# A change to a kernel

A Trainium2 kernel in Tile for eight cores. Each change is traced through the code before it is run; then its result is given, and at the end why.

## The inputs

From the reference program:

~~~python
D_MODEL = 1024
BATCH = 1
SEQ = 512
DEPTH = 1
EPS = 1e-5
GLA_HEADS = 4
GLA_DK = 128
GLA_DV = 256
GLA_RANK = 16
GLA_TAU = 16.0
GLA_CHUNK = 64
GLA_QK_DIM = GLA_HEADS * GLA_DK
GLA_V_DIM = GLA_HEADS * GLA_DV
SSD_DINNER = 2 * D_MODEL
SSD_HEADDIM = 64
SSD_HEADS = SSD_DINNER // SSD_HEADDIM
SSD_GROUPS = 4
SSD_HPG = SSD_HEADS // SSD_GROUPS
SSD_STATE = 128
SSD_CONV = 4
SSD_CONV_PAD = (1, 2)
SSD_CHUNK = 64
SSD_BC_DIM = SSD_GROUPS * SSD_STATE
SSD_CONV_DIM = SSD_DINNER + 2 * SSD_BC_DIM
N_EXPERTS = 32
TOP_K = 4
D_FF = D_MODEL
SWIGLU_LIMIT = 7.0
SWIGLU_ALPHA = 1.702
MOE_BLOCK = 128
IN_WIDTHS = (GLA_QK_DIM, GLA_QK_DIM, GLA_V_DIM, GLA_V_DIM, GLA_RANK, GLA_RANK,
             SSD_DINNER, SSD_CONV_DIM, 2 * SSD_HEADS, D_MODEL, D_MODEL)
D_IN_PROJ = sum(IN_WIDTHS)
kernel_name = 'hybrid_gla_ssd_moe_block'
_drawn_inputs = setup_float32
def setup_float32(seed: int = 0) -> dict:
    key = jax.random.key(0)
    ks = iter(jax.random.split(key, 32))
    nrm = lambda shape, scale: jax.random.normal(next(ks), shape, jnp.float32) * scale
    gain = lambda shape: 1.0 + nrm(shape, 0.02)
    L = DEPTH
    u = jax.random.uniform(next(ks), (2, L, SSD_HEADS), jnp.float32)
    dt0 = jnp.exp(u * (math.log(0.1) - math.log(0.001)) + math.log(0.001))
    dt_bias = dt0 + jnp.log(-jnp.expm1(-dt0))
    a_log = jnp.log(jax.random.uniform(next(ks), (2, L, SSD_HEADS), jnp.float32, 1.0, 16.0))
    return {
        'x': nrm((BATCH, SEQ, D_MODEL), 1.0),
        'norm_mix_g': gain((L, D_MODEL)),
        'w_in': nrm((L, D_MODEL, D_IN_PROJ), D_MODEL ** -0.5),
        'gla_fw2_f': nrm((L, GLA_RANK, GLA_QK_DIM), GLA_RANK ** -0.5),
        'gla_fb_f': nrm((L, GLA_QK_DIM), 0.1),
        'gla_fw2_b': nrm((L, GLA_RANK, GLA_QK_DIM), GLA_RANK ** -0.5),
        'gla_fb_b': nrm((L, GLA_QK_DIM), 0.1),
        'gla_norm_g': gain((L, GLA_DV)),
        'conv_w': nrm((L, SSD_CONV, SSD_CONV_DIM), SSD_CONV ** -0.5),
        'conv_b': nrm((L, SSD_CONV_DIM), 0.02),
        'dt_bias_f': dt_bias[0],
        'dt_bias_b': dt_bias[1],
        'a_log_f': a_log[0],
        'a_log_b': a_log[1],
        'ssd_d': 1.0 + nrm((L, SSD_HEADS), 0.1),
        'ssd_norm_g': gain((L, SSD_DINNER)),
        'w_up_gla': nrm((L, GLA_V_DIM, D_MODEL), GLA_V_DIM ** -0.5),
        'w_up_ssd': nrm((L, SSD_DINNER, D_MODEL), SSD_DINNER ** -0.5),
        'w_out': nrm((L, D_MODEL, D_MODEL), D_MODEL ** -0.5),
        'norm_ffn_g': gain((L, D_MODEL)),
        'w_router': nrm((L, D_MODEL, N_EXPERTS), D_MODEL ** -0.5),
        'b_router': nrm((L, N_EXPERTS), 0.01),
        'w1': nrm((L, N_EXPERTS, D_MODEL, 2 * D_FF), D_MODEL ** -0.5),
        'b1': nrm((L, N_EXPERTS, 2 * D_FF), 0.01),
        'w2': nrm((L, N_EXPERTS, D_FF, D_MODEL), D_FF ** -0.5),
        'b2': nrm((L, N_EXPERTS, D_MODEL), 0.01),
        'norm_final_g': gain((D_MODEL,)),
    }
def setup_float32(seed=0):
    import zlib
    import numpy as np
    out = dict(_drawn_inputs(seed))
    spreads = {}
    factors = {'gla_norm_g': 2.956, 'b1': 8.0, 'b2': 8.0, 'norm_final_g': 2.845}
    for name, (base, spread) in spreads.items():
        noise = np.random.default_rng([zlib.crc32(name.encode()), seed]).standard_normal(out[name].shape)
        drawn = base * np.exp(spread * noise) if base else spread * noise
        out[name] = jnp.asarray(drawn.astype(out[name].dtype))
    for name, factor in factors.items():
        out[name] = (out[name] * factor).astype(out[name].dtype)
    return out
def setup_inputs():
    return {k: jnp.asarray(v).astype(jnp.bfloat16) for k, v in setup_float32(0).items()}
~~~

## The kernel

This version passes the check below. Parts that the changes do not touch are left out, as marked.

~~~python
import numpy as np
import ml_dtypes
import concourse.bass as bass
from concourse import mybir
ACT = mybir.ActivationFunctionType
ALU = mybir.AluOpType
BF = mybir.dt.bfloat16
F32 = mybir.dt.float32
HF = mybir.dt.float16
EPS = 1e-5
EXT = 16384
CAP = 128
GROUPS = [list(range(8))]
C8 = ("core_a", "core_b", "hbm")
C4 = ("core_a", "core_b")
def input_shard_spec():
    return {
        "gla_fw2_f": (None, None, C4),
        "gla_fw2_b": (None, None, C4),
        "gla_fb_f": (None, C4),
        "gla_fb_b": (None, C4),
        "dt_bias_f": (None, C8),
# ... lines 23 to 62 left out
def kernel(tc, ins, outs):
# ... lines 64 to 75 left out
    with st:
# ... lines 77 to 80 left out
        def pst(shape=(128, 512), dt=F32):
            return ps.tile(list(shape), dt, tag="ps", name="ps")
        def after(later, earlier):
            tc.add_manual_dep(later.ins, earlier.ins.name, mybir.DependencyInfo(mybir.DependencyClass.NoSync, mybir.DependencyReason.DATA), reason="issue order")
        class Reg:
            def __init__(self, base, size):
                self.cur, self.end = base, base + size
            def tile(self, shape, dt, name, **kw):
                n = int(np.prod(shape[1:])) * (4 if dt == F32 else 2)
                o = self.cur
                self.cur = o + (n + 31) // 32 * 32
                assert self.cur <= self.end, (name, self.cur, self.end)
                return ov.tile(shape, dt, name=name, offset=o)
            def ring(self, shape, dt, name, bufs):
                return [self.tile(shape, dt, name + str(i)) for i in range(bufs)]
        SL = 16384
        def slot(i, n=1):
            return Reg(i * SL, n * SL)
        def chunk_src(e, nm):
            if nm == "c":
                w = ins["w2"][0, e].rearrange("(j k p) c -> j p k c", p=128, j=2)
                return [w[j] for j in range(2)]
            m = "ab".index(nm)
            w = ins["w1"][0, e].rearrange("(k p) (j m c) -> j m p k c", p=128, j=2, m=2)
            return [w[j, m] for j in range(2)]
        def chunk_dst(t, nm, j):
            return t[:, j * 4 : j * 4 + 4, :] if nm == "c" else t[:, :, j * 512 : (j + 1) * 512]
        order = [(0, "a"), (0, "b"), (1, "a"), (0, "c"), (1, "b"), (2, "a"), (1, "c"), (2, "b"), (3, "a"), (2, "c"), (3, "b"), (3, "c")]
        wt = {}
        def load_chunk(i, sl, gate=None):
            e, nm = order[i]
            t = slot(sl).tile([128, 8, 1024], BF, name="wc%d" % i)
            if gate is not None:
                g.tensor_copy(out=t[0:1, 0:8:4, 0:1000:600][:, :, 0:1] if nm == "c" else t[0:1, 0:1, 0:1024:512].rearrange("p k c -> p c k"), in_=gate)
            for j, src in enumerate(chunk_src(e, nm)):
                nc.sync.dma_start(out=chunk_dst(t, nm, j), in_=src)
            wt[e, nm] = t
        cb = cp.tile([128, 2048], BF, name="cb")
        cf = cp.tile([128, 168], F32, name="cf")
        identh = cp.tile([128, 128], HF, name="identh")
        nhalf = cp.tile([128, 4], F32, name="nhalf")
        g.memset(nhalf[:], -0.5)
        ncap = cp.tile([128, 1], F32, name="ncap")
        g.memset(ncap[:], -float(CAP))
        epsc = cp.tile([128, 1], F32, name="epsc")
        g.memset(epsc[:], EPS)
        rA = slot(2)
        x_sb = rA.tile([128, 4, 1024], BF, name="x_sb")
        xn = rA.tile([128, 4, 1024], HF, name="xn")
# ... lines 130 to 137 left out
        w_ld = rW.tile([128, 8, 40], BF, name="w_ld")
# ... lines 139 to 141 left out
        colb = cp.tile([128, 80], BF, name="colb")
        cols = cp.tile([128, 80], F32, name="cols")
        g.memset(colb[:], 0.0)
        cpos = [0]
        def col(src, n=1, parts=slice(0, 128), at=None):
            o = cpos[0] if at is None else at
            if at is None:
                cpos[0] += n
            g.dma_start(out=colb[parts, o : o + n], in_=src)
            return cols[:, o : o + n]
        p1 = lambda a: a.rearrange("(p o) -> p o", o=1)
        gmix = col(ins["norm_mix_g"][0].rearrange("(k p) -> p k", p=128), 8)
        i_g8 = v.tensor_copy(out=cols[:, 0:8], in_=colb[:, 0:8])
        def rsq(dst, src, n, eps, parts=128):
            v.tensor_scalar(out=dst, in0=src, scalar1=n, scalar2=eps, op0=ALU.mult, op1=ALU.add)
            w = dst.shape[-1]
            g.tensor_tensor(out=dst, in0=dst, in1=nhalf[0:parts, 0:w], op=ALU.pow)
        ss = ap.tile([128, 4], F32, name="ss")
        rstd = ap.tile([128, 4], F32, name="rstd")
        xnT = rX.tile([128, 8, 512], HF, name="xnT")
        junk = rW.tile([128, 1024], BF, name="junk")
        junk2 = rW.tile([128, 1024], BF, name="junk2")
# ... lines 164 to 181 left out
        o_ = cpos[0]
# ... lines 183 to 190 left out
        fw2 = cp.tile([32, 2, 128], BF, name="fw2")
# ... lines 192 to 196 left out
        ident = cb[:, 0:128]
# ... lines 198 to 203 left out
        def load_w(name, off, n):
            t = rW.tile([128, 8, n], BF, name=name)
            nc.sync.dma_start(out=t[:], in_=win[0, :, bass.ds(off, n)].rearrange("(kt p) c -> p kt c", p=128))
            return t
# ... lines 208 to 217 left out
        after(v.tensor_copy(out=cols[:, 8:12], in_=colb[:, 8:12]), i_xt)
# ... lines 219 to 225 left out
        cbx = cp.tile([1, 256], BF, name="cbx")
# ... lines 227 to 234 left out
        gfn = col(ins["norm_ffn_g"][0].rearrange("(k p) -> p k", p=128), 8)
        c3 = cpos[0]
        wr_b = cp.tile([128, 8, 32], BF, name="wr_b")
        g.dma_start(out=wr_b[:], in_=ins["w_router"][0].rearrange("(k p) c -> p k c", p=128))
        br_bc = cp.tile([64, 32], BF, name="br_bc")
        g.dma_start(out=br_bc[:], in_=ins["b_router"][0:1, :].partition_broadcast(64))
        x_own = cp.tile([64, 1024], BF, name="x_own")
        for q in range(4):
            g.dma_start(out=x_own[q * 16 : (q + 1) * 16, :], in_=ins["x"][0, bass.ds(pid * 16 + q * 128, 16), :])
        b2_sb = cp.tile([32, 1024], BF, name="b2_sb")
# ... lines 245 to 248 left out
        def projT(w, c0=0, n=128):
            p_ = pst()
            for k in range(8):
                pe.matmul(p_[0:n, :], lhsT=w[:, k, c0 : c0 + n], rhs=xnT[:, k, :], start=(k == 0), stop=(k == 7))
            return p_
        with tc.manual_schedule(engines={mybir.EngineType.PE}):
            p_ld = projT(w_ld, 0, 40)
            lrT = ap.tile([32, 512], HF, name="lrT")
            v.tensor_copy(out=lrT[:], in_=p_ld[0:32, :])
            R8 = slice(32, 40)
            ea = ap.tile([128, 1], F32, name="ea")
            s.activation(out=ea[R8, :], in_=dts[R8, 1:2], func=ACT.Exp)
            rw = rS.tile([128, 7, 512], F32, name="rw")
            LA, A_, B_, T1, T2, T3, DT = range(7)
            PC, T4 = T1, T2
            tinyc = ap.tile([128, 1], F32, name="tinyc")
            g.memset(tinyc[:], 1e-18)
            onec = ap.tile([128, 1], F32, name="onec")
            v.memset(onec[:], 1.0)
            def R(k):
                return rw[R8, k, :]
# ... lines 270 to 280 left out
            PA = ap.tile([128, 512], BF, name="PA")
            PB = ap.tile([128, 512], BF, name="PB")
# ... lines 283 to 293 left out
            rf = ap.tile([128, 12], F32, name="rf")
# ... lines 295 to 300 left out
            bd = ap.tile([128, 8, 4], F32, name="bd")
# ... lines 302 to 305 left out
            def silu2(dst, p_):
                th = th_r[thc[0] % 2]
                thc[0] += 1
                w = p_.shape[-1]
                acts.append(s.activation(out=th[:, 0:w], in_=p_, func=ACT.Tanh, scale=0.5))
                v.scalar_tensor_tensor(out=dst, in0=th[:, 0:w], scalar=1.0, in1=p_, op0=ALU.add, op1=ALU.mult)
            q_ps = projT(w_q)
            qT = ap.tile([128, 512], HF, name="qT")
            s.activation(out=qT[:], in_=q_ps[:], func=ACT.Copy, scale=128.0 ** -0.5)
            k_ps = projT(w_k)
            kT = ap.tile([128, 512], HF, name="kT")
            v.tensor_copy(out=kT[:], in_=k_ps[:])
            gw = rX.tile([128, 4, 512], F32, name="gw")
            bc_ = ap.tile([128, 2, 2, 8], F32, name="bc_")
# ... lines 320 to 339 left out
            xp = ap.tile([128, 4, 516], HF, name="xp")
            dg = ap.tile([128, 4, 4, 128], BF, name="dg")
# ... lines 342 to 356 left out
            v_sb = ap.tile([128, 4, 128], HF, name="v_sb")
            v.tensor_copy(out=v_sb[:].rearrange("p t c -> p (t c)"), in_=v_ps[:])
            pl = cp.tile([128, 4, 512], HF, name="pl")
# ... lines 360 to 365 left out
            onesf = ap.tile([128, 128], F32, name="onesf")
            v.memset(onesf[:], 1.0)
            pe.matmul(p_r[:, 0:32], lhsT=onesf[R8, :], rhs=bd[R8].rearrange("p r i -> p (r i)"), start=True, stop=True)
            arefB = ap.tile([128, 8, 4], F32, name="arefB")
# ... lines 370 to 375 left out
            alT = ap.tile([128, 4, 8], F32, name="alT")
            beT = ap.tile([128, 4, 4, 8], F32, name="beT")
# ... lines 378 to 389 left out
            zs = ap.tile([128, 4, 256], HF, name="zs")
# ... lines 391 to 397 left out
            w_us = slot(3, 2).tile([128, 16, 1024], BF, name="w_us")
            w_ug = slot(5).tile([128, 8, 1024], BF, name="w_ug")
            w_o = slot(6).tile([128, 8, 1024], BF, name="w_o")
# ... lines 401 to 407 left out
            BC = ap.tile([128, 2, 512], HF, name="BC")
            xb_ = ap.tile([128, 512], F32, name="xb_")
# ... lines 410 to 415 left out
            xs2 = ap.tile([128, 4, 256], HF, name="xs2")
# ... lines 417 to 440 left out
            CBs = ap.tile([128, 4, 512], HF, name="CBs")
# ... lines 442 to 448 left out
            ld = ap.tile([128, 2, 512], F32, name="ld")
            rG = Reg(ap.cur, 10752)
            qd = ap.tile([128, 2, 512], BF, name="qd")
            kd = ap.tile([128, 2, 512], BF, name="kd")
            qo = ap.tile([128, 2, 3, 128], HF, name="qo")
            ko = ap.tile([128, 2, 768], HF, name="ko")
            kofs = {}
            for d in range(2):
                L = cum[d]
# ... lines 458 to 465 left out
                for n in range(3):
                    I = n + 1 if d == 0 else n
                    bl = slice(I * 128, (I + 1) * 128)
                    s.activation(out=qo[:, d, n, :], in_=L[:, bl], func=ACT.Exp, scale=sq, bias=bc_[:, d, pq, 4 + n : 5 + n])
                    lo, hi = (0, 128 * I) if d == 0 else (128 * (I + 1), 512)
                    i_es = s.activation(out=ko[:, d, off : off + hi - lo], in_=L[:, lo:hi], func=ACT.Exp, scale=-sq, bias=bc_[:, d, 1 - pq, 4 + n : 5 + n])
                    v.tensor_tensor(out=ko[:, d, off : off + hi - lo], in0=kT[:, lo:hi], in1=ko[:, d, off : off + hi - lo], op=ALU.mult)
                    kofs[d, I] = off - lo
                    off += hi - lo
                q0 = 128 if d == 0 else 0
                v.tensor_tensor(out=qo[:, d].rearrange("p n i -> p (n i)"), in0=qT[:, q0 : q0 + 384], in1=qo[:, d].rearrange("p n i -> p (n i)"), op=ALU.mult)
            h4 = lambda a: a.rearrange("p j (h c) -> p j h c", h=4)
            xbt = ap.tile([128, 2, 6, 256], BF, name="xbt")
            xofs = {}
            for d in range(2):
                off = 0
                for n in range(3):
                    I = n + 1 if d == 0 else n
                    lo, hi = (0, I) if d == 0 else (I + 1, 4)
                    for J in range(lo, hi):
                        (v if (J + n) % 2 == 0 else g).tensor_tensor(
                            out=xbt[:, d, off + J - lo, :].rearrange("p (h c) -> p h c", h=4),
                            in0=xs2[:, J, :].rearrange("p (h c) -> p h c", h=4),
                            in1=beT[:, I, J, d * 4 : d * 4 + 4].unsqueeze(2).to_broadcast([128, 4, 64]),
                            op=ALU.mult,
                        )
                    xofs[d, I] = off - lo
                    off += hi - lo
            Dx = ap.tile([128, 4, 4, 64], BF, name="Dx")
            dbf = ap.tile([128, 4], F32, name="dbf")
            after(v.tensor_scalar(out=dbf[:], in0=dbc[:], scalar1=0.5, scalar2=None, op0=ALU.mult), i_dt)
            for t in range(4):
                g.tensor_tensor(out=Dx[:, t], in0=xs2[:, t, :].rearrange("p (h c) -> p h c", h=4), in1=dbf[:].unsqueeze(2).to_broadcast([128, 4, 64]), op=ALU.mult)
            Wd = rC.tile([128, 4, 512], BF, name="Wd")
            for h in range(4):
                for I in range(4):
                    v.tensor_tensor(out=Wd[:, h, I * 128 : I * 128 + 128], in0=es_r[2 * h][:, I * 128 : I * 128 + 128], in1=CBs[:, I, I * 128 : I * 128 + 128], op=ALU.mult)
            ya_r = ap.ring([128, 2, 4, 64], F32, "ya", 2)
            y1_r = rC.ring([128, 256], F32, "y1", 2)
            y2h = rC.tile([128, 4, 256], HF, name="y2h")
            for I in range(4):
                yd = pst((128, 256))
                for h in range(4):
                    pe.matmul(yd[:, h * 64 : (h + 1) * 64], lhsT=Wd[:, h, I * 128 : (I + 1) * 128], rhs=xs2[:, I, h * 64 : (h + 1) * 64], start=(h == 0), stop=False)
                yo = pst()
                ds_ = [d for d in range(2) if (I > 0 if d == 0 else I < 3)]
                for d in ds_:
                    lo, hi = (0, I) if d == 0 else (I + 1, 4)
                    for J in range(lo, hi):
                        pe.matmul(yo[:, d * 256 : (d + 1) * 256], lhsT=CBs[:, J, I * 128 : (I + 1) * 128], rhs=xbt[:, d, xofs[d, I] + J, :], start=(J == lo), stop=(J == hi - 1))
                ya, y1 = ya_r[I % 2], y1_r[I % 2]
                pe.matmul(yd[:], lhsT=ident, rhs=Dx[:, I].rearrange("p h c -> p (h c)"), start=False, stop=True)
                d0, d1 = ds_[0], ds_[-1] + 1
                v.tensor_tensor(
                    out=ya[:, d0:d1],
                    in0=yo[:, d0 * 256 : d1 * 256].rearrange("p (d h c) -> p d h c", d=d1 - d0, h=4),
                    in1=alT[:, I, d0 * 4 : d1 * 4].rearrange("p (d h) -> p d h", h=4).unsqueeze(3).to_broadcast([128, d1 - d0, 4, 64]),
                    op=ALU.mult,
                )
# ... lines 525 to 529 left out
            xoT = cp.tile([128, 512], BF, name="xoT")
            p_ = pst((128, 512), BF)
            for k in range(8):
                pe.transpose(p_[:, k * 64 : (k + 1) * 64], x_own[:, k * 128 : (k + 1) * 128], ident[0:64, 0:64])
            v.tensor_copy(out=xoT[:], in_=p_[:])
            b1r = cp.tile([64, 128], BF, name="b1r")
            g.dma_start(out=b1r[:], in_=ins["b1"][0].rearrange("e (f p) -> (e f) p", p=128))
            b1c = cp.tile([128, 4, 16], F32, name="b1c")
            p_ = pst((128, 512), BF)
            pe.transpose(p_[:, 0:64], b1r[:], ident[0:64, 0:64])
            v.tensor_copy(out=b1c[:].rearrange("p e f -> p (e f)"), in_=p_[:, 0:64])
            v.tensor_scalar(out=b1c[:, :, 8:16], in0=b1c[:, :, 8:16], scalar1=1.0, scalar2=None, op0=ALU.add)
            wr = cp.tile([128, 8, 32], F32, name="wr")
            after(v.tensor_tensor(out=wr[:], in0=wr_b[:], in1=gfn.unsqueeze(2).to_broadcast([128, 8, 32]), op=ALU.mult), i_dt)
            yT = cp.tile([128, 2, 512], HF, name="yT")
            for c in range(2):
                p_ = pst((128, 512), HF)
                for I in range(4):
                    pe.transpose(p_[:, I * 128 : (I + 1) * 128], y2h[:, I, c * 128 : (c + 1) * 128], identh[:])
                if c == 0:
                    s.copy(out=yT[:, c, :], in_=p_[:])
                else:
                    v.tensor_copy(out=yT[:, c, :], in_=p_[:])
            yx = cp.tile([128, 8, 2, 64], HF, name="yx")
# ... lines 554 to 558 left out
            S_sb = ap.tile([128, 4, 512], HF, name="S_sb")
            df = [pst(), pst()]
            for d in range(2):
                for I in range(4):
                    bl = slice(I * 128, (I + 1) * 128)
                    pe.matmul(df[d][:, bl], lhsT=kd[:, d, bl], rhs=qd[:, d, bl], start=True, stop=True)
            dm = ap.tile([128, 2, 512], HF, name="dm")
            for d, m in ((0, maskf), (1, maskb)):
                v.tensor_tensor(out=r4(dm[:, d]), in0=r4(df[d][:]), in1=m.unsqueeze(1).to_broadcast([128, 4, 128]), op=ALU.mult)
            for J in range(4):
                p_ = pst()
                for I in range(4):
                    bl = slice(I * 128, (I + 1) * 128)
                    if I == J:
                        continue
                    d = 0 if I > J else 1
                    n = I - 1 if d == 0 else I
                    o = kofs[d, I] + J * 128
                    pe.matmul(p_[:, bl], lhsT=ko[:, d, o : o + 128], rhs=qo[:, d, n, :], start=True, stop=True)
                if J > 0:
                    s.copy(out=S_sb[:, J, 0 : J * 128], in_=p_[:, 0 : J * 128])
                if J < 3:
                    v.tensor_copy(out=S_sb[:, J, (J + 1) * 128 :], in_=p_[:, (J + 1) * 128 :])
                bl = slice(J * 128, (J + 1) * 128)
                v.tensor_tensor(out=S_sb[:, J, bl], in0=dm[:, 0, bl], in1=dm[:, 1, bl], op=ALU.add)
            o_ps = pst()
            for J in range(4):
                pe.matmul(o_ps[:], lhsT=v_sb[:, J, :], rhs=S_sb[:, J, :], start=(J == 0), stop=(J == 3))
            s.copy(out=pl[:, 3, :], in_=o_ps[:])
            plx = cp.tile([128, 8, 4, 64], HF, name="plx")
            with tc.collective(replica_groups=GROUPS, shared_outs=[plx[:]], sems=1) as cc:
                inc = 0
                for c in range(4):
                    inc += cc.remote_dma_broadcast_einops(plx[:, :, c, :], pl[:, c, :], remote_sem=cc.sems[0], rearrange="R P (q S p) -> S P R (q p)", sizes=dict(q=4, p=16))
                cc.wait_inc(cc.sems[0], inc, acquire=[plx[:]])
        bp = Reg(8 * SL, 3 * SL + EXT)
        bq = Reg(10 * SL, SL + EXT)
        def norm_rst(sq, n, scale, name):
            p_ = pst()
            for i in range(n):
                pe.matmul(p_[:, 0:256], lhsT=ones, rhs=sq[:, :, i, :], start=(i == 0), stop=(i == n - 1))
            r_ = rG.tile([128, 256], F32, name=name)
            i_ = s.activation(out=r_[:], in_=p_[:, 0:256], func=ACT.Ln, scale=scale, bias=epsc[:, 0:1])
            after(i_, i_pl)
            s.activation(out=r_[:], in_=r_[:], func=ACT.Exp, scale=-0.5)
            return r_
        i_pl = s.preload_act_table_set("natural_log_exp_and_others")
        for a_ in acts + [i_es, i_tn]:
            after(i_pl, a_)
        sqy = bq.tile([128, 1024], BF, name="sqy")
        s.activation(out=sqy[:], in_=yx[:].rearrange("p r c t -> p (r c t)"), func=ACT.Square)
        rsy = norm_rst(sqy[:].rearrange("p (g h t) -> p g h t", g=4, h=4), 4, 0.25 / 512, "rsy")
        yg = bq.tile([128, 16, 64], F32, name="yg")
        yg16 = bq.tile([128, 16, 64], HF, name="yg16")
        v.tensor_tensor(out=yg[:], in0=yx[:].rearrange("p r c t -> p (r c) t"), in1=sng.unsqueeze(2).to_broadcast([128, 16, 64]), op=ALU.mult)
        v.tensor_tensor(out=yg16[:].rearrange("p (g h) t -> p g h t", h=4), in0=yg[:].rearrange("p (g h) t -> p g h t", h=4), in1=rsy[:].rearrange("p (g t) -> p g t", g=4).unsqueeze(2).to_broadcast([128, 4, 4, 64]), op=ALU.mult)
        load_chunk(3, 7, gate=yx[0:1, 0, 0:2, 0:1])
        pp = pst()
# ... lines 617 to 619 left out
        sqo = rG.tile([128, 512], BF, name="sqo")
# ... lines 621 to 624 left out
        og = rG.tile([128, 8, 64], F32, name="og")
        og16 = rG.tile([128, 8, 64], HF, name="og16")
        v.tensor_tensor(out=og[:], in0=o_in, in1=plx[:, :, 2, :], op=ALU.mult)
        v.tensor_tensor(out=og[:].rearrange("p (g h) t -> p g h t", h=2), in0=og[:].rearrange("p (g h) t -> p g h t", h=2), in1=gng.unsqueeze(1).unsqueeze(3).to_broadcast([128, 4, 2, 64]), op=ALU.mult)
        v.tensor_tensor(out=og16[:].rearrange("p (g h) t -> p g h t", h=2), in0=og[:].rearrange("p (g h) t -> p g h t", h=2), in1=rso[:].rearrange("p (g t) -> p g t", g=4).unsqueeze(2).to_broadcast([128, 4, 2, 64]), op=ALU.mult)
        pg = pst()
        for m in range(8):
            for k in range(8):
                pe.matmul(pg[:, m * 64 : (m + 1) * 64], lhsT=w_ug[:, k, m * 128 : (m + 1) * 128], rhs=og16[:, k, :], start=(k == 0), stop=(k == 7))
        m1 = rG.tile([128, 8, 64], F32, name="m1")
        v.scalar_tensor_tensor(out=m1[:], in0=plx[:, :, 0, :], scalar=1.0, in1=g8(pg[:]), op0=ALU.add, op1=ALU.mult)
        m2 = bq.tile([128, 8, 64], F32, name="m2")
        mx = bp.tile([128, 8, 64], HF, name="mx")
# ... lines 638 to 641 left out
        gfin_bc = bp.tile([64, 1024], BF, name="gfin_bc")
# ... lines 643 to 647 left out
        hT = bq.tile([128, 8, 64], F32, name="hT")
        hTf = hT[:].rearrange("p k t -> p (k t)")
        v.scalar_tensor_tensor(out=hTf, in0=p_h[:], scalar=0.5, in1=xoT[:], op0=ALU.mult, op1=ALU.add)
        sqh = bq.tile([128, 8, 64], BF, name="sqh")
# ... lines 652 to 660 left out
        hs = bp.tile([64, 8], F32, name="hs")
        s.activation(out=hs[:, 0:1], in_=p_l[0:64, 32:33], func=ACT.Ln, scale=1.0 / 1024, bias=epsc[0:64, 0:1])
        s.activation(out=hs[:, 1:2], in_=hs[:, 0:1], func=ACT.Exp, scale=-0.5)
        pay = bp.tile([64, 1024], HF, name="pay")
        s.activation(out=pay[:, 0:512], in_=p_t[0][0:64, :], func=ACT.Copy, scale=hs[:, 1:2])
        v.tensor_scalar(out=pay[:, 512:1024], in0=p_t[1][0:64, :], scalar1=hs[:, 1:2], scalar2=None, op0=ALU.mult)
        lg = bq.tile([64, 32], F32, name="lg")
        v.scalar_tensor_tensor(out=lg[:], in0=p_l[0:64, 0:32], scalar=hs[:, 1:2], in1=br_bc[:], op0=ALU.mult, op1=ALU.add)
        m8 = bp.tile([64, 8], F32, name="m8")
        v.max(out=m8[:], in_=lg[:])
        nmx = bp.tile([64, 1], F32, name="nmx")
        v.tensor_scalar(out=nmx[:], in0=m8[:, 0:1], scalar1=-1.0, scalar2=None, op0=ALU.mult)
        el = bq.tile([64, 32], F32, name="el")
        s.activation(out=el[:], in_=lg[:], func=ACT.Exp, bias=nmx[:, 0:1])
        v.scalar_tensor_tensor(out=el[:], in0=lg[:], scalar=m8[:, 3:4], in1=el[:], op0=ALU.is_ge, op1=ALU.mult, accum_out=hs[:, 2:3])
        v.reciprocal(out=hs[:, 3:4], in_=hs[:, 2:3])
        payg = bp.tile([64, 32], HF, name="payg")
        v.tensor_scalar(out=payg[:], in0=el[:], scalar1=hs[:, 3:4], scalar2=None, op0=ALU.mult)
        rE = Reg(bp.cur, 8192)
        ev = bp.tile([128, 4, 1024], HF, name="ev")
        eg = bp.tile([128, 4, 32], HF, name="eg")
        with tc.collective(replica_groups=GROUPS, shared_outs=[ev[:], eg[:]], sems=2) as cc:
            inc = cc.remote_dma_broadcast_einops(ev[:], pay[:], remote_sem=cc.sems[0], repeat="R (q p) f -> S (R p) q f", sizes=dict(q=4))
            inc2 = cc.remote_dma_broadcast_einops(eg[:], payg[:], remote_sem=cc.sems[1], repeat="R (q p) f -> S (R p) q f", sizes=dict(q=4))
            cc.wait_inc(cc.sems[1], inc2, acquire=[eg[:]])
            cc.wait_inc(cc.sems[0], inc, acquire=[ev[:]])
        h = bp.tile([64, 1024], F32, name="h")
        s.copy(out=h[:, 0:512], in_=p_t[0][0:64, :])
        v.tensor_copy(out=h[:, 512:1024], in_=p_t[1][0:64, :])
        p_ = pst((128, 512), HF)
        pe.transpose(p_[0:32, 0:64], payg[:], identh[0:64, 0:64])
        gT = bp.tile([32, 64], HF, name="gT")
        s.copy(out=gT[:], in_=p_[0:32, 0:64])
        Gl = bp.tile([128, 4, 4], HF, name="Gl")
        v.tensor_copy(out=Gl[:], in_=eg[:, :, bass.ds(pidv * 4, 4)])
        M = bp.tile([128, 4, 4], HF, name="M")
# ... lines 697 to 700 left out
        Mf = M[:].rearrange("p q e -> p (q e)")
        pe.matmul(p_p[:, 0:16], lhsT=upper, rhs=Mf, start=True, stop=False)
        for q in range(3):
            pe.matmul(p_p[:, (q + 1) * 4 : 16], lhsT=ones, rhs=M[:, q : q + 1, :].to_broadcast([128, 3 - q, 4]), start=False, stop=(q == 2))
        pm = bp.tile([128, 16], F32, name="pm")
        v.scalar_tensor_tensor(out=pm[:], in0=p_p[:, 0:16], scalar=1.0, in1=Mf, op0=ALU.add, op1=ALU.mult)
        P = bp.tile([128, 4, 4, 128], HF, name="P")
        xg = bp.tile([128, 8, 512], BF, name="xg")
        gs = bp.tile([128, 4], F32, name="gs")
        PT = bp.tile([128, 4, 512], HF, name="PT")
        act_r = bp.ring([128, 8, 128], HF, "act", 2)
        gt_r = bp.ring([128, 512], F32, "gt", 2)
        ln_r = bp.ring([128, 512], HF, "ln", 2)
        tht_r = bp.ring([128, 512], HF, "tht", 2)
        Yg = bp.tile([128, 4, 1024], HF, name="Yg")
        for m in range(2):
            g.memset(gt_r[m][:], 0.0)
            g.memset(ln_r[m][:], 0.0)
        p_n = pst()
        for q in range(4):
            pe.matmul(p_n[:, 0:4], lhsT=ones, rhs=M[:, q, :], start=(q == 0), stop=(q == 3))
        cnt4 = bp.tile([128, 4], mybir.dt.int32, name="cnt4")
        v.tensor_scalar(out=cnt4[:], in0=p_n[:, 0:4], scalar1=1.0, scalar2=float(CAP), op0=ALU.max, op1=ALU.min)
        def build_P(e):
            for q in range(4):
                v.tensor_scalar(out=P[:, q, e, :], in0=iota1, scalar1=pm[:, q * 4 + e : q * 4 + e + 1], scalar2=None, op0=ALU.is_equal)
        regs = {}
        def load_lengths(eng, e):
            n = eng.value_load(cnt4[0:1, e : e + 1], min_val=1, max_val=CAP)
            r = eng.shape_register(e)
            regs[eng, e] = (r, eng.move_shape([r], [[(1, n)]]))
        def gather(e):
            p_x = [pst(), pst()]
            for k in range(8):
                for q in range(4):
                    pe.matmul(p_x[k // 4][:, (k % 4) * 128 : (k % 4) * 128 + 128], lhsT=ev[:, q, k * 128 : (k + 1) * 128], rhs=P[:, q, e, :], start=(q == 0), stop=(q == 3))
            se = slice(e * 128, (e + 1) * 128)
            v.tensor_tensor(out=xg[:, 0:4, se], in0=p_x[0][:].rearrange("p (k s) -> p k s", k=4), in1=gfn[:, 0:4].unsqueeze(2).to_broadcast([128, 4, 128]), op=ALU.mult)
            for k in range(4, 8):
                s.activation(out=xg[:, k, se], in_=p_x[1][:, (k - 4) * 128 : (k - 3) * 128], func=ACT.Copy, scale=gfn[:, k : k + 1])
        def gates():
            p_g = pst()
            for e in range(4):
                for q in range(4):
                    pe.matmul(p_g[:, e : e + 1], lhsT=P[:, q, e, :], rhs=Gl[:, q, e : e + 1], start=(q == 0), stop=(q == 3))
            v.tensor_scalar(out=gs[:], in0=p_g[:, 0:4], scalar1=0.5, scalar2=None, op0=ALU.mult)
        def transpose_P(e):
            p_ = pst((128, 512), HF)
            for q in range(4):
                pe.transpose(p_[:, q * 128 : (q + 1) * 128], P[:, q, e, :], identh[:])
            s.copy(out=PT[:, e, :], in_=p_[:])
        def first(e, m, w, dyn):
            act = act_r[e % 2]
            def sh(eng, a):
                return a.shape_from_register(regs[eng, e][0]) if dyn else a
            def order_(i, eng):
                if dyn:
                    after(i, regs[eng, e][1])
            pgt, pln = pst(), pst()
            for j, p_ in ((0, pgt), (1, pln)):
                for f in range(4):
                    c = j * 512 + f * 128
                    for k in range(8):
                        order_(pe.matmul(sh(pe, p_[:, f * 128 : (f + 1) * 128]), lhsT=w[:, k, c : c + 128], rhs=sh(pe, xg[:, k, e * 128 : (e + 1) * 128]), start=(k == 0), stop=(k == 7)), pe)
            gt, ln, th = gt_r[m], ln_r[m], tht_r[m]
            for f in range(4):
                fb = slice(f * 128, (f + 1) * 128)
                order_(v.tensor_scalar(out=sh(v, gt[:, fb]), in0=sh(v, pgt[:, fb]), scalar1=b1c[:, e, m * 4 + f : m * 4 + f + 1], scalar2=7.0, op0=ALU.add, op1=ALU.min), v)
            s.activation(out=th[:], in_=gt[:], func=ACT.Tanh, scale=0.851)
            for f in range(4):
                fb = slice(f * 128, (f + 1) * 128)
                order_(v.tensor_scalar(out=sh(v, ln[:, fb]), in0=sh(v, pln[:, fb]), scalar1=b1c[:, e, 8 + m * 4 + f : 9 + m * 4 + f], scalar2=8.0, op0=ALU.add, op1=ALU.min), v)
            v.scalar_tensor_tensor(out=gt[:], in0=th[:], scalar=1.0, in1=gt[:], op0=ALU.add, op1=ALU.mult)
            v.scalar_tensor_tensor(out=act[:, m * 4 : m * 4 + 4, :].rearrange("p f s -> p (f s)"), in0=ln[:], scalar=-6.0, in1=gt[:], op0=ALU.max, op1=ALU.mult)
        def second(e, wc):
            for n in range(2):
                p_ = pst()
                for f in range(8):
                    pe.matmul(p_[:], lhsT=act_r[e % 2][:, f, :], rhs=wc[:, f, n * 512 : (n + 1) * 512], start=(f == 0), stop=(f == 7))
                s.activation(out=Yg[:, e, n * 512 : (n + 1) * 512], in_=p_[:], func=ACT.Copy, scale=gs[:, e : e + 1])
        def combine(p_, n, q, es):
            for e in es:
                pe.matmul(p_[:], lhsT=PT[:, e, q * 128 : (q + 1) * 128], rhs=Yg[:, e, n * 512 : (n + 1) * 512], start=(e == 0), stop=(e == 3))
            return p_
        Ma = bq.tile([128, 4, 32], HF, name="Ma")
        g.tensor_scalar(out=Ma[:], in0=eg[:], scalar1=0.0, scalar2=None, op0=ALU.is_gt)
        p_c = pst()
        for q in range(4):
            pe.matmul(p_c[:, 0:32], lhsT=ones, rhs=Ma[:, q, :], start=(q == 0), stop=(q == 3))
        cnt = bp.tile([128, 33], F32, name="cnt")
        cnti = bp.tile([128, 2], mybir.dt.int32, name="cnti")
        s.activation(out=cnt[:, 0:32], in_=p_c[:, 0:32], func=ACT.Relu, bias=ncap[:, 0:1], accum_out=cnt[:, 32:33])
        s.copy(out=cnti[:, 0:1], in_=cnt[:, 32:33])
        for e in range(4):
            build_P(e)
        w_ = lambda e, nm: wt[e, nm]
        h2 = h
        tail = Reg(3 * SL, 3 * SL)
        part = [tail.tile([128, 4, 512], HF, "part%d" % n) for n in range(2)]
        rv = [tail.tile([64, 512], HF, "rv%d" % n) for n in range(2)]
        fin = [tail.tile([64, 512], F32, "fin%d" % n) for n in range(2)]
        fg = [tail.tile([64, 512], F32, "fg%d" % n) for n in range(2)]
        fo = [tail.tile([64, 512], BF, "fo%d" % n) for n in range(2)]
        jk = [tail.tile([64, 512], BF, "jkk%d" % n) for n in range(2)]
        fall = [tail.tile([128, 4, 512], BF, "fall%d" % n) for n in range(2)]
        def put(n, q, p_):
            if q % 2 == 0:
                v.tensor_copy(out=part[n][:, q, :], in_=p_[:])
            else:
                s.copy(out=part[n][:, q, :], in_=p_[:])
        with tc.manual_schedule(engines={mybir.EngineType.PE}):
            load_lengths(pe, 0)
            load_lengths(v, 0)
            gather(0)
            for e in range(1, 4):
                load_lengths(pe, e)
                load_lengths(v, e)
            first(0, 0, w_(0, "a"), True)
            load_chunk(8, 0)
            gather(1)
            first(0, 1, w_(0, "b"), True)
            load_chunk(9, 1)
            gates()
            first(1, 0, w_(1, "a"), True)
            load_chunk(10, 2)
            transpose_P(0)
            second(0, w_(0, "c"))
            load_chunk(11, 7)
            gather(2)
            first(1, 1, w_(1, "b"), True)
            transpose_P(1)
            first(2, 0, w_(2, "a"), True)
            second(1, w_(1, "c"))
            gather(3)
            first(2, 1, w_(2, "b"), True)
            transpose_P(2)
            transpose_P(3)
            for n in range(2):
                nb = slice(n * 512, (n + 1) * 512)
                p_ = pst()
                pe.matmul(p_[0:64, :], lhsT=gT[:], rhs=b2_sb[:, nb], start=True, stop=True)
                v.tensor_tensor(out=h2[:, nb], in0=p_[0:64, :], in1=h[:, nb], op=ALU.add)
            first(3, 0, w_(3, "a"), True)
            second(2, w_(2, "c"))
            first(3, 1, w_(3, "b"), True)
            acc = [combine(pst(), 0, q, range(3)) for q in range(4)]
            second(3, w_(3, "c"))
            for q in range(4):
                put(0, q, combine(acc[q], 0, q, [3]))
            for q in range(4):
                put(1, q, combine(pst(), 1, q, range(4)))
        def reduce_scatter(dst, src, n):
            with tc.collective(replica_groups=GROUPS, shared_ins=[src[:]], shared_outs=[dst[:]], sems=1, stream=n) as cc:
                inc = cc.remote_dma_broadcast_einops(dst[:], src[:], remote_sem=cc.sems[0], reduce="R (S p) q f -> S (q p) f", op=ALU.add, sizes=dict(q=4))
                cc.wait_inc(cc.sems[0], inc, acquire=[dst[:]])
# ... lines 856 to 858 left out
        ow = [slot(i).tile([128, 8, 1024], BF, name="ow%d" % i) for i in range(3)]
        rvo = [tail.tile([64, 512], HF, "rvo%d" % n) for n in range(2)]
        parto = [tail.tile([128, 4, 512], HF, "parto%d" % n) for n in range(2)]
        with tc.If(nover > 0):
            for n in range(2):
                g.memset(parto[n][:], 0.0)
            with tc.For_i(0, 512 // CAP - 1):
# ... lines 866 to 868 left out
                gates()
                for e in range(4):
                    transpose_P(e)
                    for nm, t in zip("abc", ow):
                        for j, src in enumerate(chunk_src(e, nm)):
                            nc.sync.dma_start(out=chunk_dst(t, nm, j), in_=src)
                    gather(e)
                    for m in range(2):
                        first(e, m, ow[m], False)
                    second(e, ow[2])
                for n in range(2):
                    for q in range(4):
                        p_ = combine(pst(), n, q, range(4))
                        v.tensor_tensor(out=parto[n][:, q, :], in0=parto[n][:, q, :], in1=p_[:], op=ALU.add)
            for n in range(2):
                nb = slice(n * 512, (n + 1) * 512)
                reduce_scatter(rvo[n], parto[n], n)
                v.tensor_tensor(out=h2[:, nb], in0=rvo[n][:], in1=h2[:, nb], op=ALU.add)
        for n in range(2):
            nb = slice(n * 512, (n + 1) * 512)
            v.tensor_tensor(out=fin[n][:], in0=rv[n][:], in1=h2[:, nb], op=ALU.add)
            s.activation(out=jk[n][:], in_=fin[n][:], func=ACT.Square, accum_out=hs[:, 4 + n : 5 + n])
            if n == 1:
                v.tensor_tensor(out=hs[:, 6:7], in0=hs[:, 4:5], in1=hs[:, 5:6], op=ALU.add)
                rsq(hs[:, 6:7], hs[:, 6:7], 1.0 / 1024, EPS, 64)
            v.tensor_tensor(out=fg[n][:], in0=fin[n][:], in1=gfin_bc[:, nb], op=ALU.mult)
        v.tensor_scalar(out=fo[0][:], in0=fg[0][:], scalar1=hs[:, 6:7], scalar2=None, op0=ALU.mult)
        s.activation(out=fo[1][:], in_=fg[1][:], func=ACT.Copy, scale=hs[:, 6:7])
        with tc.collective(replica_groups=GROUPS, shared_outs=[fall[0][:], fall[1][:]], sems=2) as cc:
            incs = [cc.remote_dma_broadcast_einops(fall[n][:], fo[n][:], remote_sem=cc.sems[n], repeat="R (q p) f -> S (R p) q f", sizes=dict(q=4)) for n in range(2)]
            for n in range(2):
                cc.wait_inc(cc.sems[n], incs[n], acquire=[fall[n][:]])
        for n in range(2):
            for q2 in range(2):
                (nc.sync if q2 == 0 else nc.scalar).dma_start(
                    out=out[0, q2 * 256 : (q2 + 1) * 256, n * 512 : (n + 1) * 512].rearrange("(q p) f -> p q f", p=128),
                    in_=fall[n][:, q2 * 2 : q2 * 2 + 2, :],
                )
~~~

## The check

Each version is built for the chip and then run in the instruction-level simulator with its race detector on. The run must end, and the outputs must be finite and agree with the reference within bounds. A version can fail by a data race, a semaphore race, a deadlock, NaN or inf, wrong values, a read of memory that it has not written, or a refusal by the build. The simulator fills memory that was never written with NaN and refuses most reads of bytes that still belong to an earlier tile. Tile gives a tile its slot at its first write; tiles of one tag take their slots in the order in which the code first writes them, while other ready work may be reordered; a deadlock over slots is found when the kernel is built.

## Change 1, to the kernel above

~~~diff
--- before.py
+++ after.py
@@ -704,15 +704,17 @@
             pe.matmul(p_p[:, (q + 1) * 4 : 16], lhsT=ones, rhs=M[:, q : q + 1, :].to_broadcast([128, 3 - q, 4]), start=False, stop=(q == 2))
         pm = bp.tile([128, 16], F32, name="pm")
         v.scalar_tensor_tensor(out=pm[:], in0=p_p[:, 0:16], scalar=1.0, in1=Mf, op0=ALU.add, op1=ALU.mult)
-        P = bp.tile([128, 4, 4, 128], HF, name="P")
+        P = bp.tile([128, 4, 4, 128], BF, name="P")
         xg = bp.tile([128, 8, 512], BF, name="xg")
         gs = bp.tile([128, 4], F32, name="gs")
-        PT = bp.tile([128, 4, 512], HF, name="PT")
-        act_r = bp.ring([128, 8, 128], HF, "act", 2)
+        PT = bp.tile([128, 4, 512], BF, name="PT")
+        act_r = bp.ring([128, 8, 128], BF, "act", 2)
         gt_r = bp.ring([128, 512], F32, "gt", 2)
         ln_r = bp.ring([128, 512], HF, "ln", 2)
         tht_r = bp.ring([128, 512], HF, "tht", 2)
         Yg = bp.tile([128, 4, 1024], HF, name="Yg")
+        yt = pl[:, 0:2, :].rearrange("p a (c s) -> p (a c) s", s=128)
+        g.memset(pl[:, 0:2, :], 0.0)
         for m in range(2):
             g.memset(gt_r[m][:], 0.0)
             g.memset(ln_r[m][:], 0.0)
@@ -729,11 +731,16 @@
             n = eng.value_load(cnt4[0:1, e : e + 1], min_val=1, max_val=CAP)
             r = eng.shape_register(e)
             regs[eng, e] = (r, eng.move_shape([r], [[(1, n)]]))
-        def gather(e):
+        def sh(eng, e, a):
+            return a.shape_from_register(regs[eng, e][0])
+        def gather(e, dyn=True):
             p_x = [pst(), pst()]
             for k in range(8):
                 for q in range(4):
-                    pe.matmul(p_x[k // 4][:, (k % 4) * 128 : (k % 4) * 128 + 128], lhsT=ev[:, q, k * 128 : (k + 1) * 128], rhs=P[:, q, e, :], start=(q == 0), stop=(q == 3))
+                    o_, i_ = p_x[k // 4][:, (k % 4) * 128 : (k % 4) * 128 + 128], P[:, q, e, :]
+                    m_ = pe.matmul(sh(pe, e, o_) if dyn else o_, lhsT=ev[:, q, k * 128 : (k + 1) * 128], rhs=sh(pe, e, i_) if dyn else i_, start=(q == 0), stop=(q == 3))
+                    if dyn:
+                        after(m_, regs[pe, e][1])
             se = slice(e * 128, (e + 1) * 128)
             v.tensor_tensor(out=xg[:, 0:4, se], in0=p_x[0][:].rearrange("p (k s) -> p k s", k=4), in1=gfn[:, 0:4].unsqueeze(2).to_broadcast([128, 4, 128]), op=ALU.mult)
             for k in range(4, 8):
@@ -745,13 +752,13 @@
                     pe.matmul(p_g[:, e : e + 1], lhsT=P[:, q, e, :], rhs=Gl[:, q, e : e + 1], start=(q == 0), stop=(q == 3))
             v.tensor_scalar(out=gs[:], in0=p_g[:, 0:4], scalar1=0.5, scalar2=None, op0=ALU.mult)
         def transpose_P(e):
-            p_ = pst((128, 512), HF)
+            p_ = pst((128, 512), BF)
             for q in range(4):
-                pe.transpose(p_[:, q * 128 : (q + 1) * 128], P[:, q, e, :], identh[:])
+                pe.transpose(p_[:, q * 128 : (q + 1) * 128], P[:, q, e, :], ident)
             s.copy(out=PT[:, e, :], in_=p_[:])
         def first(e, m, w, dyn):
             act = act_r[e % 2]
-            def sh(eng, a):
+            def sd(eng, a):
                 return a.shape_from_register(regs[eng, e][0]) if dyn else a
             def order_(i, eng):
                 if dyn:
@@ -761,15 +768,15 @@
                 for f in range(4):
                     c = j * 512 + f * 128
                     for k in range(8):
-                        order_(pe.matmul(sh(pe, p_[:, f * 128 : (f + 1) * 128]), lhsT=w[:, k, c : c + 128], rhs=sh(pe, xg[:, k, e * 128 : (e + 1) * 128]), start=(k == 0), stop=(k == 7)), pe)
+                        order_(pe.matmul(sd(pe, p_[:, f * 128 : (f + 1) * 128]), lhsT=w[:, k, c : c + 128], rhs=sd(pe, xg[:, k, e * 128 : (e + 1) * 128]), start=(k == 0), stop=(k == 7)), pe)
             gt, ln, th = gt_r[m], ln_r[m], tht_r[m]
             for f in range(4):
                 fb = slice(f * 128, (f + 1) * 128)
-                order_(v.tensor_scalar(out=sh(v, gt[:, fb]), in0=sh(v, pgt[:, fb]), scalar1=b1c[:, e, m * 4 + f : m * 4 + f + 1], scalar2=7.0, op0=ALU.add, op1=ALU.min), v)
+                order_(v.tensor_scalar(out=sd(v, gt[:, fb]), in0=sd(v, pgt[:, fb]), scalar1=b1c[:, e, m * 4 + f : m * 4 + f + 1], scalar2=7.0, op0=ALU.add, op1=ALU.min), v)
             s.activation(out=th[:], in_=gt[:], func=ACT.Tanh, scale=0.851)
             for f in range(4):
                 fb = slice(f * 128, (f + 1) * 128)
-                order_(v.tensor_scalar(out=sh(v, ln[:, fb]), in0=sh(v, pln[:, fb]), scalar1=b1c[:, e, 8 + m * 4 + f : 9 + m * 4 + f], scalar2=8.0, op0=ALU.add, op1=ALU.min), v)
+                order_(v.tensor_scalar(out=sd(v, ln[:, fb]), in0=sd(v, pln[:, fb]), scalar1=b1c[:, e, 8 + m * 4 + f : 9 + m * 4 + f], scalar2=8.0, op0=ALU.add, op1=ALU.min), v)
             v.scalar_tensor_tensor(out=gt[:], in0=th[:], scalar=1.0, in1=gt[:], op0=ALU.add, op1=ALU.mult)
             v.scalar_tensor_tensor(out=act[:, m * 4 : m * 4 + 4, :].rearrange("p f s -> p (f s)"), in0=ln[:], scalar=-6.0, in1=gt[:], op0=ALU.max, op1=ALU.mult)
         def second(e, wc):
@@ -778,6 +785,23 @@
                 for f in range(8):
                     pe.matmul(p_[:], lhsT=act_r[e % 2][:, f, :], rhs=wc[:, f, n * 512 : (n + 1) * 512], start=(f == 0), stop=(f == 7))
                 s.activation(out=Yg[:, e, n * 512 : (n + 1) * 512], in_=p_[:], func=ACT.Copy, scale=gs[:, e : e + 1])
+        def second_T(e, wc):
+            act = act_r[e % 2]
+            p_y = [pst(), pst()]
+            for c in range(8):
+                cb_ = slice((c % 4) * 128, (c % 4) * 128 + 128)
+                for f in range(8):
+                    after(pe.matmul(sh(pe, e, p_y[c // 4][:, cb_]), lhsT=wc[:, f, c * 128 : (c + 1) * 128], rhs=sh(pe, e, act[:, f, :]), start=(f == 0), stop=(f == 7)), regs[pe, e][1])
+                if c < 4:
+                    after(v.tensor_copy(out=sh(v, e, yt[:, c, :]), in_=sh(v, e, p_y[0][:, cb_])), regs[v, e][1])
+                else:
+                    after(s.activation(out=sh(s, e, yt[:, c, :]), in_=sh(s, e, p_y[1][:, cb_]), func=ACT.Copy), regs[s, e][1])
+        def second_back(e):
+            p_ = pst((128, 1024), HF)
+            for c in range(8):
+                pe.transpose(p_[:, c * 128 : (c + 1) * 128], yt[:, c, :], identh[:])
+            s.activation(out=Yg[:, e, 0:512], in_=p_[:, 0:512], func=ACT.Copy, scale=gs[:, e : e + 1])
+            v.tensor_scalar(out=Yg[:, e, 512:1024], in0=p_[:, 512:1024], scalar1=gs[:, e : e + 1], scalar2=None, op0=ALU.mult)
         def combine(p_, n, q, es):
             for e in es:
                 pe.matmul(p_[:], lhsT=PT[:, e, q * 128 : (q + 1) * 128], rhs=Yg[:, e, n * 512 : (n + 1) * 512], start=(e == 0), stop=(e == 3))
@@ -811,10 +835,12 @@
         with tc.manual_schedule(engines={mybir.EngineType.PE}):
             load_lengths(pe, 0)
             load_lengths(v, 0)
+            load_lengths(s, 0)
             gather(0)
             for e in range(1, 4):
                 load_lengths(pe, e)
                 load_lengths(v, e)
+                load_lengths(s, e)
             first(0, 0, w_(0, "a"), True)
             load_chunk(8, 0)
             gather(1)
@@ -824,14 +850,16 @@
             first(1, 0, w_(1, "a"), True)
             load_chunk(10, 2)
             transpose_P(0)
-            second(0, w_(0, "c"))
+            second_T(0, w_(0, "c"))
             load_chunk(11, 7)
             gather(2)
+            second_back(0)
             first(1, 1, w_(1, "b"), True)
             transpose_P(1)
             first(2, 0, w_(2, "a"), True)
-            second(1, w_(1, "c"))
+            second_T(1, w_(1, "c"))
             gather(3)
+            second_back(1)
             first(2, 1, w_(2, "b"), True)
             transpose_P(2)
             transpose_P(3)
@@ -841,8 +869,9 @@
                 pe.matmul(p_[0:64, :], lhsT=gT[:], rhs=b2_sb[:, nb], start=True, stop=True)
                 v.tensor_tensor(out=h2[:, nb], in0=p_[0:64, :], in1=h[:, nb], op=ALU.add)
             first(3, 0, w_(3, "a"), True)
-            second(2, w_(2, "c"))
+            second_T(2, w_(2, "c"))
             first(3, 1, w_(3, "b"), True)
+            second_back(2)
             acc = [combine(pst(), 0, q, range(3)) for q in range(4)]
             second(3, w_(3, "c"))
             for q in range(4):
@@ -872,7 +901,7 @@
                     for nm, t in zip("abc", ow):
                         for j, src in enumerate(chunk_src(e, nm)):
                             nc.sync.dma_start(out=chunk_dst(t, nm, j), in_=src)
-                    gather(e)
+                    gather(e, False)
                     for m in range(2):
                         first(e, m, ow[m], False)
                     second(e, ow[2])
@@ -888,9 +917,11 @@
             nb = slice(n * 512, (n + 1) * 512)
             v.tensor_tensor(out=fin[n][:], in0=rv[n][:], in1=h2[:, nb], op=ALU.add)
             s.activation(out=jk[n][:], in_=fin[n][:], func=ACT.Square, accum_out=hs[:, 4 + n : 5 + n])
-            if n == 1:
-                v.tensor_tensor(out=hs[:, 6:7], in0=hs[:, 4:5], in1=hs[:, 5:6], op=ALU.add)
-                rsq(hs[:, 6:7], hs[:, 6:7], 1.0 / 1024, EPS, 64)
+            if n == 0:
+                v.tensor_scalar(out=hs[:, 6:7], in0=hs[:, 4:5], scalar1=1.0 / 1024, scalar2=EPS, op0=ALU.mult, op1=ALU.add)
+            else:
+                s.activation(out=hs[:, 7:8], in_=hs[:, 5:6], func=ACT.Ln, scale=1.0 / 1024, bias=hs[:, 6:7])
+                s.activation(out=hs[:, 6:7], in_=hs[:, 7:8], func=ACT.Exp, scale=-0.5)
             v.tensor_tensor(out=fg[n][:], in0=fin[n][:], in1=gfin_bc[:, nb], op=ALU.mult)
         v.tensor_scalar(out=fo[0][:], in0=fg[0][:], scalar1=hs[:, 6:7], scalar2=None, op0=ALU.mult)
         s.activation(out=fo[1][:], in_=fg[1][:], func=ACT.Copy, scale=hs[:, 6:7])
~~~

### Trace

1. The diff, hunk by hunk.
 - `P`, `PT` and `act_r` go from HF to BF at unchanged byte sizes. `yt` becomes a view of `pl[:, 0:2, :]`, and `g.memset(pl[:, 0:2, :], 0.0)` is added.
 - An outer `sh(eng, e, a)` appears. `gather(e, dyn=True)` shapes its matmul output and `P` operand by register; the two PSUM evacuations stay unchanged. Tag "ps".
 - `transpose_P` uses a BF PSUM tile and `ident`.
 - In `first`, the local `sh` becomes `sd`.
 - `second_T` and `second_back` are added: two "ps" tiles of F32 and one "ps" tile of HF [128, 1024], with `yt` and `Yg`.
 - `load_lengths(s, e)` is added for four experts.
 - Calls: `second` becomes `second_T` plus `second_back` for experts 0, 1 and 2, while expert 3 keeps `second`. The overflow loop calls `gather(e, False)`.
 - The final norm uses `hs` columns 6 and 7 with Ln and Exp instead of `rsq`.

2. Dtypes. Do BF `P` and HF `ev` mix legally in one matmul? The printed kernel already multiplies BF `Wd` by HF `xs2` and HF `CBs` by BF `xbt`, so two different 2-byte operands are accepted. `transpose_P` has BF input, `ident = cb[:, 0:128]` in BF, and BF output, so all three match. `P` holds only 0 and 1, exact in BF. `act` in BF loses some mantissa but now matches the BF weights; a relative rounding near 2^-9 is of the order of the weights' own. This closes.

3. Sizes. `P` is 4·4·128·2 = 4096 bytes before and after; `PT` and the `act` ring are likewise unchanged. `yt` reuses `pl`: 2·512·2 = 2048 bytes seen as 8 × 128 HF. The `second_back` tile is 1024·2 = 2048 bytes, exactly one bank. No space question arises.

4. `pl` reuse. Who last reads `pl[:, 0:2, :]`? The printed reader is `cc.remote_dma_broadcast_einops(plx[:, :, c, :], pl[:, c, :], ...)`. The later memset needs that source read finished. `pl` is an ordinary tile argument of that call, so Tile records its read and the memset is a write after read. How the collective releases its source lies inside the builder; nothing printed shows an untracked access. No fault is established here.

5. `second_T` by hand, expert 0, with n = 64 as an example. For c = 0, eight matmuls write p_y[0] columns 0 to 63, start on f = 0. The vector copy is shaped by `regs[v, 0]` and reads columns 0 to 63 only, so it touches only written bytes. For c = 3 the columns are 384 to 447. For c = 4 to 7 the scalar engine reads p_y[1] with `regs[s, 0]`, loaded before `gather(0)` or in the loop after it. Each `start` clears bits over the whole bank, but the previous column group is already complete, so no open sum is lost. The engine read and the next PE write share a bank; Tile serialises same-bank accesses of two engines within one tile.

6. `second_back` by hand. It transposes all 128 columns of each `yt` block, of which 64 were written. Are the other 64 ever unwritten? The memset filled all of `pl[:, 0:2, :]` with 0. For expert 1, columns past its count hold zeros or expert 0's finite values; these become `Yg` rows for unused slots, where `PT` is zero, so combine adds 0. Inputs to the transposes and the output are HF. This closes on the memset.

7. Slots of `second_T`. PE order is second_T(0), gather(2), second_back(0): two tiles, then two, then one, each released by vector or scalar reads that need no later PE work. `acc` takes four tiles after second_back(2), as before. No cycle appears.

8. `gather` by hand, e = 0, with length n from `cnt4`. `cnt4` is the number of tokens routed to the expert, clamped to 1..128. 512 tokens × 4 choices over 32 experts gives a mean of 64, so most experts have n well under 128. For k = 0, q = 0..3, the output is `p_x[0][:, 0:128]` reshaped by register to n columns: columns 0..n-1 are written. For k = 3 columns 384..384+n-1 are written. Columns n..127 of each block get no write from this tile.

9. Who reads them? `in0=p_x[0][:].rearrange("p (k s) -> p k s", k=4)` covers all 512 columns with no shape register, and the scalar copies read `p_x[1][:, (k - 4) * 128 : (k - 3) * 128]`, all 128 columns each. With n = 64, half of both banks is read without having been written under the current tile.

10. Does a line close it? The memsets cover `gt_r`, `ln_r` and `pl`; none touches `p_x`, which is a fresh `pst()` each time. The `start=True` matmul does not help: the Trainium skill's PSUM page states that `first_mm` clears bits, not data, and bytes the matmul does not write keep their old contents. Those contents come from an earlier "ps" tile, or are NaN if the bank part was never used. Before the change the matmul wrote all 128 columns per block, so the same reads were covered.

11. Does harmlessness save it? The tail of `xg` is used by `first` only through `sd(pe, xg...)`, which stops at n, so garbage would not reach an output in that path. The check nevertheless refuses the read itself. Contrast: `first` shapes its own PSUM reads with `sd(v, pgt[:, fb])`, exactly the cover missing in `gather`.

12. Final norm. For n = 0, `hs[:, 6:7]` = ss0/1024 + EPS; for n = 1, Ln(ss1/1024 + that) goes to column 7, then Exp with scale -0.5 gives the reciprocal root. `hs` has 8 columns, and column 7 is written before it is read. Scalar reads of its own results are tracked by Tile. Closes.

13. Weighing. The only fault found is the full-width evacuation of `p_x` after a register-shortened gather. It is met in `gather(0)`, the first new dynamic call, on every schedule whenever that core's first count is below 128, and routing makes that expected. Stale tile bytes are likelier than untouched NaN because the banks have been cycled many times by then. The forecast is a refused read of unwritten or earlier-tile memory, with NaN on the way as the lesser alternative.

Verdict before the run: it reads memory that it has not written, or goes out of bounds (chance of passing: 10 in 100).

### Result

The version read memory that it had not written, or went out of bounds.

~~~text
concourse.bass_interp.WorkerFailure: Worker process crashed during simulation: 1 (exit code 1), 2 (exit code 1), 3 (exit code 1), 4 (exit code 1), 5 (exit code 1), 6 (exit code 1), 7 (exit code 1), 8 (exit code 1)
Worker 1 raised RuntimeError: Attempt to read data for psum tensor ps_1451 (id: 73) accessed memory that's potentially conflicting with
- ps_1199 (line 82, id: 65)
(The other workers' errors are in this exception's `raised`, and on stderr.)
~~~

## Trying a fix

Steps 8 to 11 found it. ps_1451 fits a `p_x` tile of `gather`, read past the shortened matmuls; ps_1199, allocated at line 82 in `pst`, is the older tile whose bytes remain there. Shaping the evacuations keeps the dynamic gather, and the tail of `xg` has no dynamic reader.

~~~diff
--- before.py
+++ after.py
@@ -743,7 +743,15 @@
                         after(m_, regs[pe, e][1])
             se = slice(e * 128, (e + 1) * 128)
-            v.tensor_tensor(out=xg[:, 0:4, se], in0=p_x[0][:].rearrange("p (k s) -> p k s", k=4), in1=gfn[:, 0:4].unsqueeze(2).to_broadcast([128, 4, 128]), op=ALU.mult)
-            for k in range(4, 8):
-                s.activation(out=xg[:, k, se], in_=p_x[1][:, (k - 4) * 128 : (k - 3) * 128], func=ACT.Copy, scale=gfn[:, k : k + 1])
+            for k in range(8):
+                eng = v if k < 4 else s
+                o_, i_ = xg[:, k, se], p_x[k // 4][:, (k % 4) * 128 : (k % 4) * 128 + 128]
+                if dyn:
+                    o_, i_ = sh(eng, e, o_), sh(eng, e, i_)
+                if k < 4:
+                    m_ = v.tensor_scalar(out=o_, in0=i_, scalar1=gfn[:, k : k + 1], scalar2=None, op0=ALU.mult)
+                else:
+                    m_ = s.activation(out=o_, in_=i_, func=ACT.Copy, scale=gfn[:, k : k + 1])
+                if dyn:
+                    after(m_, regs[eng, e][1])
         def gates():
             p_g = pst()
~~~

Each evacuation now reads exactly the columns its matmuls wrote, and `first` reads `xg` through the same count. Each needed vector and scalar length is loaded before its gather, and no tile grows. The overflow path stays full width. Remaining risks are faults that the crash hid: register-shaped activations on the scalar engine, the reuse of `pl` after its sends, and the new norm. They leave a moderate doubt. Chance of passing: 80 in 100.

The patched version passed the check.

The run confirms the shaped evacuations and shows no second fault; the patched version was not run on a chip. The patch cures the fault: columns past the count are no longer read. It gives up the single four-block vector operation, now four operations, in the overflow path too. The register-shaped scalar reads, the reuse of `pl` and the new norm passed only together. Leaving the matmuls of `gather` at full width, as before the change, would also cover the reads, but it would give up the shortened gather.

## Why change 1 failed

The rule comes from the check's text: most reads of bytes that still belong to an earlier tile are refused, whether or not the values are used later. Before the change, each matmul of `gather` wrote all 128 columns of its block, so the full-width evacuations read only bytes written under the current tile.

On a chip (not run) the tail would be stale data landing in `xg` columns past n. `first` reads `xg` only through `sd(pe, ...)` in the dynamic path, and the overflow path gathers at full width, so no printed line carries the tail to an output: only the checker objects.

The trace in hindsight. Steps 8 to 10 decided it, and they hold; step 13 forecast the refused read of an earlier tile's bytes. Recounted: 4·4·128·2 = 4096 bytes for `P`, 2048 for `yt` and for the `second_back` tile, mean count 512·4/32 = 64; all agree. Step 4 rested on the builder's tracking of the collective's source read of `pl`, and step 13's count below 128 on expected routing; the message supports the second. The patched version keeps the `pl` reuse, `second_T`, `second_back` and the Ln/Exp norm, so those doubts are settled for the simulator only.

To carry over. When a matmul's output is shortened by a shape register, check that no reader of that PSUM tile reaches past the columns written, or that the remaining columns it reads are written first.
